# A change to a kernel

A Trainium2 kernel in raw Bass. Each change is traced through the code before it is run; then its result is given, and at the end why.

## The inputs

From the reference program:

~~~python
D_MODEL = 1024
BATCH = 1
SEQ = 512
DEPTH = 1
DEC_BATCH = 1
DEC_SEQ = 32
PAST_LEN = 1024
CHUNK = 64
D_MIX = D_MODEL
D_MLSTM = D_MIX // 2
D_RET = D_MIX - D_MLSTM
H_M = 4
H_R = 4
DH_M = D_MLSTM // H_M
DH_R = D_RET // H_R
D_FF = ((8 * D_MODEL // 3 + 255) // 256) * 256
D_IN = 4 * D_MLSTM + 4 * D_RET + 2 * H_M
ROPE_BASE = 10000.0
EPS = 1e-6
GN_EPS = 1e-5
LOG_GAMMA = np.log(1.0 - 2.0 ** (-5.0 - np.arange(H_R))).astype(np.float32)
kernel_name = "hymba_mlstm_retention_macaron_stream_step"
_drawn_inputs = setup_inputs
def setup_inputs(seed: int = 0) -> dict:
    key = jax.random.key(seed)
    ks = jax.random.split(key, 24)
    nrm = jax.random.normal
    gain = lambda k, d: 1.0 + 0.02 * nrm(k, (DEPTH, d), jnp.float32)
    b_gates = jnp.concatenate([
        0.1 * nrm(ks[10], (DEPTH, H_M), jnp.float32),
        jnp.linspace(3.0, 6.0, H_M, dtype=jnp.float32)[None, :] + 0.1 * nrm(ks[11], (DEPTH, H_M), jnp.float32)], axis=-1)
    return {
        "x_prompt": nrm(ks[0], (BATCH, SEQ, D_MODEL), jnp.float32),
        "x_sample": nrm(ks[1], (DEC_BATCH, DEC_SEQ, D_MODEL), jnp.float32),
        "state_mlstm_C": 0.1 * nrm(ks[2], (DEPTH, DEC_BATCH, H_M, DH_M, DH_M), jnp.float32),
        "state_mlstm_n": 0.1 * nrm(ks[3], (DEPTH, DEC_BATCH, H_M, DH_M), jnp.float32),
        "state_mlstm_m": 0.5 * nrm(ks[4], (DEPTH, DEC_BATCH, H_M), jnp.float32),
        "state_ret_R": 0.1 * nrm(ks[5], (DEPTH, DEC_BATCH, H_R, DH_R, DH_R), jnp.float32),
        "g_ffn1": gain(ks[6], D_MODEL),
        "w_ffn1_gate": nrm(ks[7], (DEPTH, D_MODEL, D_FF), jnp.float32) * D_MODEL ** -0.5,
        "w_ffn1_up": nrm(ks[8], (DEPTH, D_MODEL, D_FF), jnp.float32) * D_MODEL ** -0.5,
        "w_ffn1_down": nrm(ks[9], (DEPTH, D_FF, D_MODEL), jnp.float32) * D_FF ** -0.5,
        "g_mix": gain(ks[12], D_MODEL),
        "w_in": nrm(ks[13], (DEPTH, D_MODEL, D_IN), jnp.float32) * D_MODEL ** -0.5,
        "b_gates": b_gates,
        "g_gn_mlstm": gain(ks[14], D_MLSTM),
        "g_gn_ret": gain(ks[15], D_RET),
        "w_out": nrm(ks[16], (DEPTH, D_MIX, D_MODEL), jnp.float32) * D_MIX ** -0.5,
        "g_ffn2": gain(ks[17], D_MODEL),
        "w_ffn2_gate": nrm(ks[18], (DEPTH, D_MODEL, D_FF), jnp.float32) * D_MODEL ** -0.5,
        "w_ffn2_up": nrm(ks[19], (DEPTH, D_MODEL, D_FF), jnp.float32) * D_MODEL ** -0.5,
        "w_ffn2_down": nrm(ks[20], (DEPTH, D_FF, D_MODEL), jnp.float32) * D_FF ** -0.5,
        "g_final": 1.0 + 0.02 * nrm(ks[21], (D_MODEL,), jnp.float32),
    }
def setup_inputs(seed=0):
    import zlib
    import numpy as np
    out = dict(_drawn_inputs(seed))
    spreads = {}
    factors = {'g_ffn1': 3.336, 'g_gn_mlstm': 8.0, 'g_gn_ret': 7.545, 'g_ffn2': 8.0, 'g_final': 2.743}
    for name, (base, spread) in spreads.items():
        noise = np.random.default_rng([zlib.crc32(name.encode()), seed]).standard_normal(out[name].shape)
        drawn = base * np.exp(spread * noise) if base else spread * noise
        out[name] = __import__('jax').numpy.asarray(drawn.astype(out[name].dtype))
    for name, factor in factors.items():
        out[name] = (out[name] * factor).astype(out[name].dtype)
    return out
~~~

## The kernel

This version passes the check below. Parts that the changes do not touch are left out, as marked.

~~~python
from contextlib import ExitStack
import numpy as np
import concourse.bass as bass
from concourse import mybir
ALU = mybir.AluOpType
ACT = mybir.ActivationFunctionType
F32 = mybir.dt.float32
F32R = mybir.dt.float32r
P = 128
H = 4
EPS = 1e-6
GN_EPS = 1e-5
# ... lines 13 to 15 left out
def shape_tables(tp, ts):
    t = tp + ts
    half = P // 2
# ... lines 19 to 30 left out
    cols = [np.concatenate([cos, cos]), np.concatenate([sin, -sin]), *decay, *cross, tail, tail_s]
# ... lines 32 to 34 left out
def hybrid_trunk_step(nc, x_prompt, x_sample, state_mlstm_C, state_mlstm_n, state_mlstm_m, state_ret_R,
# ... lines 36 to 39 left out
    TP, D = x_prompt.shape[1], x_prompt.shape[2]
    TS = x_sample.shape[1]
    T = TP + TS
    TH = T // 2
    DT = D // P
    F = w_ffn1_gate.shape[2]
    FT = F // P
    NC = TP // P
    CH = [slice(c * P, (c + 1) * P) for c in range(NC)] + [slice(TP, T)]
    V1 = P + 1
    assert D == 8 * P and T % 2 == 0 and TH <= 512 and TP == 512 and TS == 32
    STD = 4
# ... lines 52 to 54 left out
    UNITS_F, TILES_F = 2 * STD + 4 * DT, 2 * STD + 2 * DT
# ... lines 56 to 58 left out
    U_OUT = U_IN + 8 * H
    U_F2 = U_OUT + DT
# ... lines 61 to 68 stand in the diff
    T_F1 = 0
    T_GATE = T_F1 + TILES_F
# ... lines 71 to 74 left out
    T_DOWN = [[t + 2 * STD + DT * c for c in range(2)] for t in T_STD]
# ... lines 76 to 100 left out
    with ExitStack() as ctx:
        at = {"next": -(-nc.sbuf_base // 32) * 32}
        def sb(name, shape, dt=F32):
            handle = nc.alloc_sbuf_tensor_at(name, shape, dt, offset=at["next"])
            at["next"] += -(-int(np.prod(shape[1:])) * 4 // 32) * 32
            return handle
        def sem(name):
            return ctx.enter_context(nc.semaphore(name))
        xT = sb("xT", [P, DT, T])
        w_raw = sb("w_raw", [P, RAW, DT, P])
        w_hi = sb("w_hi", [P, 4, DT, P], F32R)
        w_lo = sb("w_lo", [P, 4, DT, P], F32R)
# ... lines 113 to 115 left out
        sq_sum, ident = sum_ident[:, 0:T], sum_ident[:, T:T + P]
        ones = sb("ones", [P, P])
        gains = sb("gains", [P, 5 * DT])
# ... lines 119 to 122 left out
        G_FFN1, G_MIX, G_FFN2, G_FINAL, G_GN = (DT * n for n in range(5))
        xg_region = at["next"]
        xg_hi = sb("xg_hi", [P, DT, T], F32R)
        xg_lo = sb("xg_lo", [P, DT, T], F32R)
        xg_end = at["next"]
        at["next"] = xg_region
        y_tok = sb("y_tok", [P, NC + 1, D])
        x_gain = sb("x_gain", [P, 2, T])
        rms_tok = sb("rms_tok", [P, 2, NC + 1])
# ... lines 132 to 140 stand in the diff
        h_lo = sb("h_lo", [P, FC[0], T], F32R)
        gate_n = sq
# ... lines 143 to 146 left out
        kept_region = at["next"]
        kept = sb("kept", [P, 2, 4, TH])
# ... lines 149 to 154 stand in the diff
        assert at["next"] <= ffn_end
        at["next"] = xg_region
        x_late_hi = sb("x_late_hi", [P, 4, KH, TH], F32R)
        x_late_lo = sb("x_late_lo", [P, 4, KH, TH], F32R)
        assert at["next"] <= xg_end
        at["next"] = h_region + STD * T * 4
        x_hat = sb("x_hat", [P, DT, T])
        assert at["next"] <= h_region + FC[0] * T * 4
        at["next"] = h_region + (FC[0] + STD) * T * 4
# ... lines 164 to 216 left out
        dense = [ctx.enter_context(nc.psum_tensor(f"dense{n}", [P, 2, 512], F32)) for n in range(2)]
        X = ctx.enter_context(nc.psum_tensor("core_banks", [P, 4, 512], F32))
        def bank_of(t):
            return dense[(t - (t > T_OUT + 2)) % 2]
        def mixed(c, cols=slice(0, P)):
# ... lines 222 to 242 left out
        def pair_banks(e):
            return dense[e][:, 0, 0:TH], dense[e][:, 1, 0:TH], X[:, e, 0:TH]
# ... lines 245 to 250 left out
        X_NEEDS = (4, 9, 10, 8, 11, 12, 8)
        def halves(tile):
# ... lines 253 to 261 stand in the diff
        w_loaded = [sem(f"w_loaded{n}") for n in range(RAW)]
        gates_loaded = sem("gates_loaded")
        gate_slots_zeroed = sem("gate_slots_zeroed")
        w_hi_ready = sem("w_hi_ready")
        w_lo_ready = sem("w_lo_ready")
# ... lines 267 to 273 stand in the diff
        sq_added = sem("sq_added")
        xg_hi_ready = sem("xg_hi_ready")
# ... lines 276 to 313 left out
        y_ready = sem("y_ready")
# ... lines 315 to 326 left out
        block_loaded = [[sem(f"block_loaded{e}_{o}") if o in (0, 1, 3, 4, 5) else None for o in range(BLOCKS)] for e in range(2)]
        block_summed = [[sem(f"block_summed{e}_{o}") if o in (1, 4) else None for o in range(BLOCKS)] for e in range(2)]
# ... lines 329 to 345 left out
        def chained(eng, s):
# ... lines 347 to 349 left out
                ins.then_inc(s, 1)
                eng.wait_ge(s, count[0])
# ... lines 352 to 380 stand in the diff
            def load(i, s, step, source, nk):
                if s >= RAW:
                    sp.wait_ge(w_lo_ready, s - RAW + 1 + step * i)
                sp.dma_start(w_raw[:, s % RAW, 0:nk, :], source).then_inc(w_loaded[s % RAW], 16)
            def load_pair(n, p, w):
# ... lines 386 to 389 left out
                for o, view in blocks:
                    if p - 2 in PAIRS[p >= PAIRS[1][0]]:
                        sp.wait_ge(block_lo, BLOCKS * (P_ - 2) + o + 1)
                    elif e == 0:
                        if p == 0:
                            sp.wait_ge(unit_done, U_STD[n] + 1)
                        else:
                            sp.wait_ge(block_lo, BLOCKS * (P_ - 2) + o + 1)
                    else:
                        sp.wait_ge(w_lo_ready, units_before(n, 0 if p == 1 else 1))
                    sp.dma_start(source(e, o), view).then_inc(block_loaded[e][o], 16)
            def load_down(n, c, u, w):
# ... lines 402 to 404 left out
                if u < RAW:
                    P_ = pair_index(n, PAIRS[c][-1])
                    sp.wait_ge(block_lo, BLOCKS * P_ + (2, BLOCKS, 6, 6)[s % RAW])
                load(0, s, 0, w[:, F0[c] + a:F0[c] + b, j * P:(j + 1) * P], b - a)
            def ffn(n, w_gate, w_up, w_down):
                gate_v, up_v, down_v = w_rows(w_gate), w_rows(w_up), w_rows(w_down)
                for u in range(0 if n else 2, 2 * STD):
                    load(0, U_STD[n] + u, 0, (gate_v, up_v)[u % 2][:, :, (u // 2) * P:(u // 2 + 1) * P], DT)
                    if n == 0 and u == 3:
                        sp.dma_start(w_gates[:, :, :], w_rows(w_in)[:, :, 8 * H * P:8 * H * P + 2 * H]).then_inc(gates_loaded, 16)
                for c in range(2):
                    for p in PAIRS[c]:
                        if p != PAIRS[1][0]:
                            load_pair(n, p, (gate_v, up_v)[p % 2])
                    for u in range(2 * DT):
                        load_down(n, c, u, down_v)
                        if c == 0 and u == RAW - 1:
                            load_pair(n, PAIRS[1][0], gate_v)
# ... lines 423 to 440 left out
            for state, C_out, n_out, R_out in ((state_p, C_prompt, n_prompt, R_prompt), (state_s, C_sample, n_sample, R_sample)):
                sp.dma_start(C_out[0, 0].rearrange("h d e -> d h e"), state[:, 0:H, 0:P]).then_inc(stored, 16)
                sp.dma_start(R_out[0, 0].rearrange("h d e -> d h e"), state[:, H:2 * H, 0:P]).then_inc(stored, 16)
                for hh in range(H):
                    sp.dma_start(n_out[0, 0, hh].rearrange("(d a) -> d a", a=1), state[:, hh, P:V1]).then_inc(stored, 16)
                stores += 2 + H
            for out_m, t in ((m_prompt, M_OUT), (m_sample, M_OUT + 1)):
                sp.dma_start(out_m[0, 0].rearrange("(h a) -> h a", a=1), row_small[:, t:t + 1]).then_inc(stored, 16)
                stores += 1
            sp.wait_ge(stored, 16 * stores)
            ffn(1, w_ffn2_gate, w_ffn2_up, w_ffn2_down)
            for c in (2, 3, NC, 0, 1):
                sp.wait_ge(y_done[c], 1)
                if c < NC:
                    sp.dma_start(y_prompt[0, CH[c], :], y_tok[:, c, :]).then_inc(stored, 16)
                else:
                    sp.dma_start(y_sample[0, :, :], y_tok[0:TS, c, :]).then_inc(stored, 16)
            sp.wait_ge(stored, 16 * (stores + NC + 1))
        @block.tensor
        def _(pe):
            KEEP_WARM = 6
            def product(s, out, x_hi, x_lo, kts, start, stop, slot_k0=0, ready=None):
                for n, kt in enumerate(kts):
                    if ready is not None:
                        ready(kt)
                    k = kt - slot_k0
                    passes = [(w_hi, x_hi), (w_hi, x_lo), (w_lo, x_hi)]
                    for m, (w, x) in enumerate(passes):
                        for half in range(2):
                            last = nc.tensor.matmul(
                                out[:, half, 0:TH], w[:, s % 4, k, :], x(kt)[:, half * TH:(half + 1) * TH],
                                start=start and n == 0 and m == 0, stop=stop and n == len(kts) - 1 and m == 2)
                return last
            def gates_product(kts, start, stop):
                for n, kt in enumerate(kts):
                    xg_ready(1)(kt)
                    for m, x in enumerate(xg):
                        for half in range(2):
                            last = nc.tensor.matmul(
# ... lines 480 to 491 stand in the diff
                if n:
                    pe.wait_ge(sq_added, DT * n)
                else:
                    pe.wait_ge(x_sums_spread, NC + 1)
                for half in range(2):
                    last = nc.tensor.matmul(X[:, half, 0:TH], ones[:, :], sq_sum[:, half * TH:(half + 1) * TH], start=True, stop=True)
                last.then_inc(norm_sums, 1)
            def xg_ready(n):
                return lambda kt: pe.wait_ge(xg_lo_ready, DT * n + kt + 1)
            def ffn(n, norm):
                plain(n, norm)
                for c in range(2):
                    for p in PAIRS[c]:
                        pair(n, c, p)
                    down(n, c)
# ... lines 507 to 518 stand in the diff
                    else:
                        product(s, bank_of(t), *xg, range(DT), True, True).then_inc(unit_done, 1)
            def pair(n, c, p):
# ... lines 522 to 524 left out
                for o in range(BLOCKS):
                    if o == 0:
                        if p - 2 not in PAIRS[c]:
                            pe.wait_ge(evicted, (T_STD[n] + 2 * STD if c == 0 else T_DOWN[n][0] + DT) - 1 + e)
# ... lines 529 to 575 left out
            def turn_out(i, j):
# ... lines 577 to 582 left out
                nc.tensor.transpose(X[0:TS, b + 1, 0:P], x_gain[:, j % 2, TP:T], ident[:, :]).then_inc(out_turned, 1)
            def last_tile(s, t):
                for part, cols in enumerate(LAST_COLS):
                    for u, (a, b) in enumerate(DOWN_K[1]):
                        if part == 0:
                            pe.wait_ge(w_lo_ready, s + u + 1)
# ... lines 589 to 598 left out
            def turn_last(part):
# ... lines 600 to 602 left out
                for c in LAST_CHUNKS[part]:
                    n = P if c < NC else TS
                    nc.tensor.matmul(X[0:n, 0, c:c + 1], sq_sum[:, CH[c]], ones[:, 0:1], start=True, stop=False)
                    last = nc.tensor.matmul(X[0:n, 0, c:c + 1], sq[:, CH[c]], ones[:, 0:1], start=False, stop=True)
                last.then_inc(final_sums, 1)
                pe.wait_ge(x_gained, DT + part)
                j = DT - 1
                for c in LAST_CHUNKS[part]:
# ... lines 611 to 636 stand in the diff
            def step_scores(h):
                if h < H:
# ... lines 639 to 645 left out
                if h:
                    pe.wait_ge(y_ready, h)
# ... lines 648 to 749 left out
            for j in range(3):
                product(U_OUT + j, out_tile(j), y_hi, y_lo, [DT - 1], False, True).then_inc(unit_done, 1)
            for j in range(3, DT):
                pe.wait_ge(w_lo_ready, U_OUT + j + 1)
# ... lines 754 to 757 left out
                product(U_OUT + j, out_tile(j), y_hi, y_lo, range(DT), True, True).then_inc(unit_done, 1)
            ffn(1, 2)
        @block.scalar
        def _(act):
            link = chained(act, act_step)
            def split_hi(i, s, step):
                if s >= U_END:
                    return
                if s == U_GATE:
                    act.wait_ge(gates_loaded, 16 * 4)
                    act.wait_ge(gate_slots_zeroed, 1)
                    for n in range(2):
                        last = nc.scalar.activation(w_hi[:, s % 4, :, 32 * n:32 * n + H], w_gates[:, :, H * n:H * (n + 1)], ACT.Copy)
                    last.then_inc(w_hi_ready, 1)
                    return
                loads = len([m for m in range(s % RAW, s + 1, RAW) if m != U_GATE])
                act.wait_ge(w_loaded[s % RAW], 16 * loads + 16 // RAW * step * i)
                raw = w_raw[:, s % RAW, 0:k_tiles(s), :]
                unit = down_unit(s)
                if unit is not None and unit[2] < 4:
                    act.wait_ge(product_done, BLOCKS * pair_index(unit[0], PAIRS[unit[1]][-1]) + min(2 * unit[2] + 2, BLOCKS))
                elif s >= 4:
                    act.wait_ge(unit_done, s - 3 + step * i)
                nc.scalar.activation(w_hi[:, s % 4, 0:k_tiles(s), :], raw, ACT.Copy).then_inc(w_hi_ready, 1)
            def square(j, norm):
                act.wait_ge(sq_added, DT * (norm - 1) + j)
                nc.scalar.activation(sq[:, :], xT[:, j, :], ACT.Square).then_inc(sq_ready, 1)
# ... lines 785 to 791 stand in the diff
                act.wait_ge(norm_sums, n + 1)
                nc.scalar.activation(rstd[:, :].rearrange("p (a b) -> p a b", a=2), X[:, 0:2, 0:TH], ACT.Sqrt, scale=1.0 / D,
                                     bias=eps[:, :]).then_inc(norm_root, 1)
            def ffn(n, norm):
                plain(n, norm)
                for c in range(2):
                    if c == 0:
                        first_pair(n)
                    else:
                        block_to_hi(n, PAIRS[1][0], BLOCKS - 1)
                    for p in PAIRS[c][1:] if c == 0 else PAIRS[c]:
                        pair(n, c, p)
                    Q = pair_index(n, PAIRS[c][-1]) // 2
                    pair_h_to_hi(c, PAIRS[c][-1], Q, 1)
                    pair_h_to_hi(c, PAIRS[c][-1], Q, 0)
                    down(n, c)
            def block_to_hi(n, p, o):
# ... lines 809 to 816 left out
                if p == PAIRS[c][0]:
                    act.wait_ge(unit_done, units_before(n, c) - 3 + o // 2)
                else:
                    act.wait_ge(product_done, BLOCKS * (P_ - 1) + o + 1)
                nc.scalar.activation(block_of(w_hi, n, o), source(e, o), ACT.Copy).then_inc(block_hi, 1)
# ... lines 822 to 881 left out
                    if e == 1 and o == 5:
                        silu_last(n, p - 1, Q)
# ... lines 884 to 891 stand in the diff
                        block_to_hi(n, 0, 2 * (u - 5))
                        block_to_hi(n, 0, 2 * (u - 5) + 1)
# ... lines 894 to 898 left out
                    if u % 2 == 0:
                        if n or j:
# ... lines 901 to 907 stand in the diff
                    for u in range(2):
                        k = 2 * j + u
                        if c == 1 or k + 2 < 2 * DT:
                            split_hi(0, U_DOWN[n][c] + k + 2, 0)
# ... lines 912 to 915 left out
                    if c == 0:
                        continue
# ... lines 918 to 921 left out
                    if n == 0:
                        normed_hi(0, j, T_DOWN[n][c] + j, G_MIX, 0)
                    else:
# ... lines 925 to 931 stand in the diff
                cols, chunks = LAST_COLS[part], LAST_CHUNKS[part]
                act.wait_ge(last_part_taken, part + 1)
                act.wait_ge(out_turned, DT - 2)
                nc.scalar.activation(x_gain[:, (DT - 1) % 2, cols], xT[:, DT - 1, cols], ACT.Copy,
                                     scale=gains[:, G_FINAL + DT - 1:G_FINAL + DT]).then_inc(x_gained, 1)
                act.wait_ge(final_sums, part + 1)
                a = chunks[0]
                last = nc.scalar.activation(rms_tok[:, 0, a:a + 2], X[:, 0, a:a + 2], ACT.Sqrt, scale=1.0 / D, bias=eps[:, :])
                if NC in chunks:
                    last = nc.scalar.activation(rms_tok[0:TS, 0, NC:NC + 1], X[0:TS, 0, NC:NC + 1], ACT.Sqrt, scale=1.0 / D,
                                                bias=eps[0:TS, :])
                last.then_inc(final_root, 1)
                act.wait_ge(final_rstd, part + 1)
                act.wait_ge(out_taken, DT + part)
# ... lines 946 to 970 stand in the diff
                if h:
                    act.wait_ge(mixed_done, h)
# ... lines 973 to 976 left out
                if h >= H:
                    nc.scalar.activation(k_tail[:, 0:NC, :], X[:, 0, :].rearrange("p (c d) -> p c d", c=NC), ACT.Copy,
# ... lines 979 to 981 left out
            def step_gate(h):
                act.wait_ge(evicted, T_IN + 4 * h + 4)
                if h:
                    act.wait_ge(y_ready, h)
# ... lines 986 to 996 left out
            def step_y(h):
                act.wait_ge(y_ready, h + 1)
                nc.scalar.activation(y_hi(h), y_f[:, :], ACT.Copy).then_inc(y_hi_ready, 1)
# ... lines 1000 to 1024 left out
            for h in range(2 * H):
                for u in range(4):
# ... lines 1027 to 1032 left out
                    if h == 0 and u == 2:
# ... lines 1034 to 1038 left out
                        cols = X[:, 2, 0:(NC + 1) * 64].rearrange("p (c q) -> p c q", q=64)
# ... lines 1040 to 1064 left out
        def _(dve):
            link = chained(dve, dve_step)
            def split_lo(i, s, step):
                if s >= U_END:
                    return
                dve.wait_ge(w_hi_ready, s + 1 + step * i)
                if s == U_GATE:
                    for n in range(2):
                        last = nc.vector.tensor_tensor(w_hi[:, s % 4, :, 64 + 32 * n:64 + 32 * n + H], w_gates[:, :, H * n:H * (n + 1)],
                                                       w_hi[:, s % 4, :, 32 * n:32 * n + H].bitcast(F32), ALU.subtract)
                    last.then_inc(w_lo_ready, 1)
                    return
                nk = k_tiles(s)
                nc.vector.tensor_tensor(w_lo[:, s % 4, 0:nk, :], w_raw[:, s % RAW, 0:nk, :],
                                        w_hi[:, s % 4, 0:nk, :].bitcast(F32), ALU.subtract).then_inc(w_lo_ready, 1)
            def normed_lo(i, j, norm, g, step):
                dve.wait_ge(xg_hi_ready, DT * norm + j + 1 + step * i)
                nc.vector.scalar_tensor_tensor(
                    xg_lo[:, j + step * i, :], xT[:, j + step * i, :], gains[:, bass.ds(g + j + step * i, 1)],
                    xg_hi[:, j + step * i, :].bitcast(F32), ALU.mult, ALU.subtract).then_inc(xg_lo_ready, 1)
# ... lines 1085 to 1088 left out
            def take_out(i, j):
                dve.wait_ge(out_turned, j + 1 + 2 * i)
                b = 2 * (j % 2)
                cols = bass.ds((j + 2 * i) * P, P)
                nc.vector.tensor_copy(y_tok[:, 0:NC, cols], X[:, b, :].rearrange("p (c d) -> p c d", c=NC))
                nc.vector.tensor_copy(y_tok[0:TS, NC, cols], X[0:TS, b + 1, 0:P]).then_inc(out_taken, 1)
            def ffn(n, norm):
                plain(n, norm)
                for c in range(2):
                    if c == 0:
                        first_pair(n)
                    else:
                        block_to_lo(n, PAIRS[1][0], BLOCKS - 1)
                    for p in PAIRS[c][1:] if c == 0 else PAIRS[c]:
                        pair(n, c, p)
                    last = PAIRS[c][-1]
                    Q = pair_index(n, last) // 2
                    up_last(n, last, Q)
                    pair_h_to_lo(c, last, Q, 1)
                    pair_h_to_lo(c, last, Q, 0)
                    down(n, c, norm)
# ... lines 1110 to 1250 left out
            def plain(n, norm):
                for u in range(2 * STD):
# ... lines 1253 to 1269 left out
                        sum_t2(n, 0)
                    if u == 6:
# ... lines 1272 to 1278 stand in the diff
                        if u == 6:
                            sum_t4(n, 0)
# ... lines 1281 to 1283 left out
                    dve.wait_ge(unit_done, s + 1)
                    if u % 2 == 0:
                        if n or j:
                            dve.wait_ge(silu_ready, STD * n + j)
                        nc.vector.tensor_tensor(split_cols(gate_n[:, :]), halves(bank_of(t)), split_cols(rstd[:, :]),
                                                ALU.mult).then_inc(evicted, 1)
                    else:
                        dve.wait_ge(silu_scaled, STD * n + j + 1)
                        if n or j:
                            dve.wait_ge(h_lo_ready, STD * n + j)
                        nc.vector.tensor_tensor(split_cols(h_f[:, :]), halves(bank_of(t)), split_cols(gate_r[:, :]),
                                                ALU.mult).then_inc(evicted, 1)
            def down(n, c, norm):
                for j in range(DT):
# ... lines 1298 to 1320 left out
                    nc.vector.tensor_tensor(sq[:, :], xT[:, j, :], xT[:, j, :], ALU.mult).then_inc(sq_ready, 1)
# ... lines 1322 to 1325 left out
            def add_residual(s, unit_step, i, j, tile, factor, step):
                dve.wait_ge(unit_done, s + 1 + unit_step * i)
                x = split_cols(xT[:, j + step * i, :])
                nc.vector.scalar_tensor_tensor(x, halves(tile), factor, x, ALU.mult, ALU.add).then_inc(evicted, 1)
            def last_part(part, tile):
                cols, chunks, j = LAST_COLS[part], LAST_CHUNKS[part], DT - 1
                dve.wait_ge(last_part_done, part + 1)
                nc.vector.scalar_tensor_tensor(xT[:, j, cols], tile[:, part, 0:cols.stop - cols.start], 0.5, xT[:, j, cols],
                                               ALU.mult, ALU.add).then_inc(last_part_taken, 1)
                dve.wait_ge(last_part_taken, part + 1)
                dve.wait_ge(sq_added, DT * 3 - 1)
                nc.vector.tensor_tensor(sq[:, cols], xT[:, j, cols], xT[:, j, cols], ALU.mult).then_inc(sq_ready, 1)
# ... lines 1338 to 1352 left out
                dve.wait_ge(out_taken, DT + part)
                for c in (a, NC) if NC in chunks else (a,):
# ... lines 1355 to 1373 stand in the diff
                    return nc.vector.tensor_tensor(split_cols(out), halves(bank_of(t)), split_cols(rstd[:, :]), ALU.mult)
                return nc.vector.scalar_tensor_tensor(split_cols(out), halves(bank_of(t)), scale, split_cols(rstd[:, :]),
# ... lines 1376 to 1387 left out
            def gate_rows_start():
                dve.wait_ge(unit_done, U_GATE + 1)
# ... lines 1390 to 1399 left out
                nc.vector.scalar_tensor_tensor(rows[:, F_ROW, :], rows[:, F_ROW, :], row_small[:, 1:2], rows[:, LF_ROW, :],
                                               ALU.add, ALU.add).then_inc(gates_biased, 1)
# ... lines 1402 to 1443 left out
            def step_states(h):
# ... lines 1445 to 1447 left out
                add = lambda c: X[:, 0 if c < 3 else 1, (c % 3) * V1:(c % 3 + 1) * V1]
# ... lines 1449 to 1561 left out
        def _(pool):
# ... lines 1563 to 1570 left out
            def add_square(i, j, norm, step, reset=False):
# ... lines 1572 to 1577 left out
                nc.gpsimd.tensor_tensor(sq_sum[:, :], sq_sum[:, :], sq[:, :], ALU.add).then_inc(sq_added, 1)
            def add_blocks(n, p, w):
# ... lines 1580 to 1583 left out
                nc.gpsimd.dma_start(source(e, 1), quarter(0, 0), accum_op=ALU.add).then_inc(block_summed[e][1], 16)
                pool.wait_ge(block_loaded[e][4], 16 * (P_ // 2 + 1))
                nc.gpsimd.dma_start(source(e, 4), quarter(1, 1), accum_op=ALU.add).then_inc(block_summed[e][4], 16)
            def ffn(n, norm, w_gate, w_up):
                for j in range(STD):
                    if j == 0:
                        pool.wait_ge(rstd_ready, norm + 1)
                    if j == 2:
                        add_blocks(n, 0, w_gate)
                    pool.wait_ge(silu_ready, STD * n + j + 1)
                    nc.gpsimd.tensor_tensor(gate_r[:, :], gate_s[:, :], rstd[:, :], ALU.mult).then_inc(silu_scaled, 1)
                    if j == STD - 1:
                        add_blocks(n, 1, w_up)
                    pool.wait_ge(h_hi_ready, STD * n + j + 1)
                    nc.gpsimd.tensor_tensor(h_lo[:, j, :], h_f[:, :], h_hi[:, j, :].bitcast(F32), ALU.subtract)\
                        .then_inc(h_lo_ready, 1)
                for p in range(2, NP):
                    add_blocks(n, p, (w_gate, w_up)[p % 2])
                pool.wait_ge(pair_h_lo, NP * (n + 1))
                for j in range(DT - n):
                    add_square(0, j, norm + 1, 0, reset=j == 0)
                    if n == 0 and j == DT - 2:
# ... lines 1606 to 1620 stand in the diff
            link(triangle(mask[:, :], [[1, P]], ALU.is_ge, -1e30, mult=-1))
            link(nc.gpsimd.memset(sel[:, :, :], 1.0))
# ... lines 1623 to 1654 left out
            def step_y_lo(h):
                pool.wait_ge(y_hi_ready, h + 1)
                nc.gpsimd.tensor_tensor(y_lo(h), y_f[:, :], y_hi(h).bitcast(F32), ALU.subtract).then_inc(y_lo_ready, 1)
# ... lines 1658 to 1701 left out
~~~

## The check

Each version is built for the chip and then run in the instruction-level simulator with its race detector on. The run must end, and the outputs must be finite and agree with the reference within bounds. A version can fail by a data race, a semaphore race, a deadlock, NaN or inf, wrong values, a read of memory that it has not written, or a refusal by the build. The simulator fills memory that was never written with NaN and refuses most reads of bytes that still belong to an earlier tile. The race detector takes semaphore waits and drains, with what follows from them, as order. Queue order serves between TensorE's matmuls and transposes, except in the row-tile case below; on another engine it does not order a compute instruction's write after an earlier compute instruction's read, whatever the distance. It also counts as data races, when nothing orders them, two engines on one PSUM bank and 32-partition quadrant, reads included; two matmuls from different row tiles of one tiling mode into one bank and quadrant; and two Pool instructions in which different Q7 cores both read or both write the same 16 partitions, the cores being counted from each operand's start partition. A wait on an engine's compute instruction covers its earlier compute instructions. Most reads of SBUF or PSUM bytes last written under another tensor's name are refused, padding included.

## Change 1, to the kernel above

~~~diff
--- before.py
+++ after.py
@@ -61,8 +61,15 @@
     U_END = U_F2 + UNITS_F
     U_STD = (U_F1, U_F2)
     U_DOWN = [[u + 2 * STD + 2 * DT * c for c in range(2)] for u in U_STD]
-    X_ORDER = (0, 1, NC, 2, 3)
-    X_PIECES = [(c, half) for c in X_ORDER for half in ((0, 1) if c < NC else (0,))]
+    LEFT, RIGHT = range(2)
+    X_LANDS = [(c, LEFT) for c in range(NC + 1)] + [(c, RIGHT) for c in (0, 1, NC, 2, 3)]
+    X_MOVED = {piece: n + 1 for n, piece in enumerate(X_LANDS)}
+    X_BY_ACT = ((2, RIGHT), (3, RIGHT))
+    X_BY_DVE = [piece for piece in X_LANDS if piece not in X_BY_ACT]
+    X_TAKEN = {piece: n + 1 for n, piece in enumerate(X_BY_DVE)}
+    SQUARES_ACT = [(c, LEFT) for c in range(NC)] + [(NC, LEFT), (NC, RIGHT), (0, RIGHT), (2, RIGHT)]
+    SQUARES_DVE = [(1, RIGHT), (3, RIGHT)]
+    X_COLS = [slice(0, D // 2), slice(D // 2, D)]
     LAST_CHUNKS = [(2, 3, NC), (0, 1)]
     LAST_COLS = [slice(2 * P, T), slice(0, 2 * P)]
     RAW = 4
@@ -132,9 +139,10 @@
         assert at["next"] <= xg_end
         at["next"] = stage_region = xg_end
         x_tok = sb("x_tok", [P, NC + 1, D])
-        gain_rows = sb("gain_rows", [5 * DT, P])
-        x_squared = sb("x_squared", [P, D])
-        x_sums = sb("x_sums", [P, NC + 1])
+        gain_first = sb("gain_first", [DT, P])
+        x_squared = sb("x_squared", [P, 2, NC + 1, D // 2])
+        x_sums = sb("x_sums", [P, 2, NC + 1])
+        x_total = sb("x_total", [P, NC + 1])
         at["next"] = stage_region
         h_region = at["next"]
         h_hi = sb("h_hi", [P, FC[0], T], F32R)
@@ -149,6 +157,8 @@
         pair_gate = sq, rstd
         pair_h = h_f, sq_sum
         ffn_end = at["next"]
+        at["next"] = kept_region
+        gain_rows = sb("gain_rows", [4 * DT, P])
         at["next"] = kept_region + 4 * TH * 4
         gate_s = sb("gate_s", [P, T])
         gate_r = sb("gate_r", [P, T])
@@ -253,9 +263,12 @@
             return tile[:, :, 0:TH]
         def split_cols(ap):
             return ap.rearrange("p (a b) -> p a b", a=2)
-        x_loaded = [sem(f"x_loaded{c}") for c in range(NC + 1)]
-        x_end_loaded = sem("x_end_loaded")
+        x_loaded = [[sem(f"x_loaded{c}_{half}") for half in range(2)] for c in range(NC + 1)]
+        first_gains_loaded = sem("first_gains_loaded")
         gains_loaded = sem("gains_loaded")
+        half_loaded = sem("half_loaded")
+        half_hi = sem("half_hi")
+        half_lo = sem("half_lo")
         consts_ready = sem("consts_ready")
         gains_ready = sem("gains_ready")
         gains_moved = sem("gains_moved")
@@ -267,7 +280,10 @@
         unit_done = sem("unit_done")
         x_moved = sem("x_moved")
         x_taken = sem("x_taken")
+        x_taken_act = sem("x_taken_act")
         x_summed = sem("x_summed")
+        x_summed_dve = sem("x_summed_dve")
+        x_totalled = sem("x_totalled")
         x_sums_spread = sem("x_sums_spread")
         evicted = sem("evicted")
         sq_ready = sem("sq_ready")
@@ -352,29 +368,34 @@
             return link
         def w_rows(w):
             return w[0].rearrange("(k p) n -> p k n", p=P)
+        def x_bank(c, half):
+            if c == NC:
+                return dense[1][:, 1, half * P:(half + 1) * P]
+            return X[:, c, :] if c < 3 else dense[1][:, 0, :]
+        def x_piece(c, half):
+            tiles = x_bank(c, half).rearrange("p (k d) -> p k d", k=DT // 2)
+            return xT[:, half * DT // 2:(half + 1) * DT // 2, CH[c]], tiles
         block = ctx.enter_context(nc.Block())
         @block.sync
         def _(sp):
-            def load_x(c):
-                if c == NC - 1:
-                    sp.dma_start(x_tok[:, c, 0:D // 2], x_prompt[0, CH[c], 0:D // 2]).then_inc(x_loaded[c], 16)
-                    sp.dma_start(x_tok[:, c, D // 2:D], x_prompt[0, CH[c], D // 2:D]).then_inc(x_end_loaded, 16)
-                elif c < NC:
-                    sp.dma_start(x_tok[:, c, :], x_prompt[0, CH[c], :]).then_inc(x_loaded[c], 16)
+            def load_x(c, half):
+                cols = X_COLS[half]
+                if c < NC:
+                    sp.dma_start(x_tok[:, c, cols], x_prompt[0, CH[c], cols]).then_inc(x_loaded[c][half], 16)
                 else:
-                    sp.dma_start(x_tok[0:TS, c, :], x_sample[0, :, :]).then_inc(x_loaded[c], 16)
-            load_x(0)
-            load_x(1)
-            load_x(NC)
-            load_x(2)
-            sp.dma_start(w_raw[:, 0, :, :], w_rows(w_ffn1_gate)[:, :, 0:P]).then_inc(w_loaded[0], 16)
-            for n, g in enumerate((g_ffn1, g_mix, g_ffn2)):
+                    sp.dma_start(x_tok[0:TS, c, cols], x_sample[0, :, cols]).then_inc(x_loaded[c][half], 16)
+            for c, half in X_LANDS[:NC + 1]:
+                load_x(c, half)
+            sp.dma_start(w_raw[:, 0, 0:DT // 2, :], w_rows(w_ffn1_gate)[:, 0:DT // 2, 0:P]).then_inc(half_loaded, 16)
+            for c, half in X_LANDS[NC + 1:]:
+                load_x(c, half)
+            sp.dma_start(w_raw[:, 0, DT // 2:DT, :], w_rows(w_ffn1_gate)[:, DT // 2:DT, 0:P]).then_inc(w_loaded[0], 16)
+            sp.dma_start(w_raw[:, 1, :, :], w_rows(w_ffn1_up)[:, :, 0:P]).then_inc(w_loaded[1], 16)
+            for n, g in enumerate((g_mix, g_ffn2)):
                 sp.dma_start(gain_rows[n * DT:(n + 1) * DT, :], g[0].rearrange("(k p) -> k p", p=P)).then_inc(gains_loaded, 16)
-            sp.dma_start(gain_rows[G_FINAL:G_FINAL + DT, :], g_final.rearrange("(k p) -> k p", p=P)).then_inc(gains_loaded, 16)
-            sp.dma_start(gain_rows[G_GN:G_GN + H, :], g_gn_mlstm[0].rearrange("(k p) -> k p", p=P)).then_inc(gains_loaded, 16)
-            sp.dma_start(gain_rows[G_GN + H:G_GN + 2 * H, :], g_gn_ret[0].rearrange("(k p) -> k p", p=P)).then_inc(gains_loaded, 16)
-            load_x(3)
-            sp.dma_start(w_raw[:, 1, :, :], w_rows(w_ffn1_up)[:, :, 0:P]).then_inc(w_loaded[1], 16)
+            sp.dma_start(gain_rows[2 * DT:3 * DT, :], g_final.rearrange("(k p) -> k p", p=P)).then_inc(gains_loaded, 16)
+            sp.dma_start(gain_rows[3 * DT:3 * DT + H, :], g_gn_mlstm[0].rearrange("(k p) -> k p", p=P)).then_inc(gains_loaded, 16)
+            sp.dma_start(gain_rows[3 * DT + H:4 * DT, :], g_gn_ret[0].rearrange("(k p) -> k p", p=P)).then_inc(gains_loaded, 16)
             sp.dma_start(row_small[:, 0:1], b_gates[0, 0:H].rearrange("(h a) -> h a", a=1)).then_inc(gates_loaded, 16)
             sp.dma_start(row_small[:, 1:2], b_gates[0, H:2 * H].rearrange("(h a) -> h a", a=1)).then_inc(gates_loaded, 16)
             sp.dma_start(row_small[:, 2:3], state_mlstm_m[0, 0].rearrange("(h a) -> h a", a=1)).then_inc(gates_loaded, 16)
@@ -480,12 +501,11 @@
                                 bank_of(T_GATE)[:, half, 0:TH], w_hi[:, U_GATE % 4, kt, :], x(kt)[:, half * TH:(half + 1) * TH],
                                 start=start and n == 0 and m == 0, stop=stop and n == len(kts) - 1 and m == 1)
                 return last
-            SUMS_K = (5, 5, 6)
+            SUMS_K = (4, 5, 6)
             xg = (lambda kt: xg_hi[:, kt, :]), (lambda kt: xg_lo[:, kt, :])
             h_halves = (lambda kt: h_hi[:, kt, :]), (lambda kt: h_lo[:, kt, :])
             def tile_free(t, i=0, step=0):
                 if t < 2:
-                    pe.wait_ge(x_taken, len(X_PIECES) - 2 * (1 - t))
                     return
                 pe.wait_ge(evicted, t - 1 + step * i)
             def norm_sums_of(n):
@@ -507,12 +527,22 @@
             def plain(n, norm):
                 for u in range(2 * STD):
                     s, t = U_STD[n] + u, T_STD[n] + u
+                    if n == 0 and u == 0:
+                        first_unit()
+                        continue
                     pe.wait_ge(w_lo_ready, s + 1)
                     tile_free(t)
-                    if u == 0:
+                    if n == 0 and u == 1:
+                        product(s, bank_of(t), *xg, range(SUMS_K[0]), True, False)
+                        norm_sums_of(0)
+                        product(s, bank_of(t), *xg, range(SUMS_K[0], DT), False, True).then_inc(unit_done, 1)
+                    elif n == 0 and u == 2:
+                        pe.wait_ge(gains_loaded, 16 * 5)
+                        nc.tensor.transpose(X[:, 3, DT:5 * DT], gain_rows[:, :], ident[0:4 * DT, 0:4 * DT]).then_inc(gains_moved, 1)
+                        product(s, bank_of(t), *xg, range(DT), True, True).then_inc(unit_done, 1)
+                    elif u == 0:
                         product(s, bank_of(t), *xg, range(SUMS_K[norm]), True, False, ready=xg_ready(norm))
-                        if n:
-                            pe.wait_ge(y_ready, 2 * H)
+                        pe.wait_ge(y_ready, 2 * H)
                         norm_sums_of(norm)
                         product(s, bank_of(t), *xg, range(SUMS_K[norm], DT), False, True, ready=xg_ready(norm))\
                             .then_inc(unit_done, 1)
@@ -611,26 +641,35 @@
                     out = X[:, 2, CH[c]] if c < NC else X[0:TS, 3, 0:P]
                     last = nc.tensor.transpose(out, x_gain[:, j % 2, CH[c]], ident[:, :])
                 last.then_inc(out_turned, 1)
+            def turn_x(c, half):
+                pe.wait_ge(x_loaded[c][half], 16)
+                if half == RIGHT:
+                    pe.wait_ge(x_taken, X_TAKEN[(c, LEFT)])
+                r = P if c < NC else TS
+                for k in range(DT // 2):
+                    j = half * DT // 2 + k
+                    last = nc.tensor.transpose(x_bank(c, half)[:, k * r:(k + 1) * r], x_tok[0:r, c, j * P:(j + 1) * P], ident[0:r, 0:r])
+                last.then_inc(x_moved, 1)
+            def first_unit():
+                pieces = iter(X_LANDS)
+                for _ in range(NC + 1):
+                    turn_x(*next(pieces))
+                pe.wait_ge(gains_ready, 1)
+                for _ in range(KEEP_WARM):
+                    nc.tensor.transpose(X[:, 3, 0:P], x_tok[:, 0, 0:P], ident[:, :])
+                turn_x(*next(pieces))
+                pe.wait_ge(half_lo, 1)
+                for kt in range(DT):
+                    if kt == DT // 2:
+                        pe.wait_ge(w_lo_ready, 1)
+                    last = product(0, bank_of(0), *xg, [kt], kt == 0, kt == DT - 1, ready=xg_ready(0))
+                    for _ in range((1, 2, 1, 0, 0, 0, 0, 0)[kt]):
+                        turn_x(*next(pieces))
+                last.then_inc(unit_done, 1)
             pe.wait_ge(consts_ready, 2)
-            for c, half in X_PIECES:
-                if (c, half) == (NC - 1, 0):
-                    pe.wait_ge(gains_loaded, 16 * 6)
-                    nc.tensor.transpose(X[:, 3, 0:5 * DT], gain_rows[:, :], ident[0:5 * DT, 0:5 * DT]).then_inc(gains_moved, 1)
-                pe.wait_ge(x_end_loaded if (c, half) == (NC - 1, 1) else x_loaded[c], 16)
-                if c == NC:
-                    for j in range(DT):
-                        last = nc.tensor.transpose(X[:, 2, j * TS:(j + 1) * TS], x_tok[0:TS, c, j * P:(j + 1) * P],
-                                                   ident[0:TS, 0:TS])
-                else:
-                    if c >= 2:
-                        pe.wait_ge(x_taken, X_PIECES.index((c - 2, half)) + 1)
-                    for k in range(DT // 2):
-                        j = half * DT // 2 + k
-                        last = nc.tensor.transpose(dense[c % 2][:, half, k * P:(k + 1) * P], x_tok[:, c, j * P:(j + 1) * P],
-                                                   ident[:, :])
-                last.then_inc(x_moved, 1)
-            for _ in range(KEEP_WARM):
-                nc.tensor.transpose(X[:, 1, 0:P], x_tok[:, 0, 0:P], ident[:, :])
+            pe.wait_ge(first_gains_loaded, 16)
+            nc.tensor.transpose(X[:, 3, 0:DT], gain_first[:, :], ident[0:DT, 0:DT]).then_inc(gains_moved, 1)
+            ffn(0, 0)
             ffn(0, 0)
             def p(h, what, cols):
                 return projected(h, what)[:, cols]
@@ -785,7 +824,7 @@
             def normed_hi(i, j, t, g, step):
                 if t is not None:
                     act.wait_ge(evicted, t + 1 + step * i)
-                act.wait_ge(gains_ready, 1)
+                act.wait_ge(gains_ready, 1 if t is None else 2)
                 nc.scalar.activation(xg_hi[:, j + step * i, :], xT[:, j + step * i, :], ACT.Copy,
                                      scale=gains[:, bass.ds(g + j + step * i, 1)]).then_inc(xg_hi_ready, 1)
             def root(n):
@@ -884,8 +923,14 @@
             def plain(n, norm):
                 for u in range(2 * STD):
                     s, t, j = U_STD[n] + u, T_STD[n] + u, u // 2
-                    if u + 2 < 2 * STD:
+                    if n == 0 and u == 0:
                         split_hi(0, s + 2, 0)
+                        split_hi(0, s + 3, 0)
+                    elif u + 2 < 2 * STD and (n or u > 1):
+                        split_hi(0, s + 2, 0)
+                    if n == 0 and u == 2:
+                        act.wait_ge(gains_moved, 2)
+                        nc.scalar.activation(gains[:, DT:5 * DT], X[:, 3, DT:5 * DT], ACT.Copy).then_inc(gains_ready, 1)
                     if u in (4, 5, 6):
                         x_to_hi(n, u - 4)
                     if u >= 5:
@@ -901,7 +946,6 @@
                             act.wait_ge(silu_scaled, STD * n + j)
                         nc.scalar.activation(gate_s[:, :], gate_n[:, :], ACT.Silu).then_inc(silu_ready, 1)
                     else:
-                        act.wait_ge(gains_ready, 1)
                         nc.scalar.activation(h_hi[:, j, :], h_f[:, :], ACT.Copy).then_inc(h_hi_ready, 1)
             def down(n, c):
                 for j in range(DT):
@@ -925,7 +969,7 @@
                         act.wait_ge(evicted, T_DOWN[n][c] + j + 1)
                         if j >= 2:
                             act.wait_ge(out_turned, j - 1)
-                        act.wait_ge(gains_ready, 1)
+                        act.wait_ge(gains_ready, 2)
                         nc.scalar.activation(x_gain[:, j % 2, :], xT[:, j, :], ACT.Copy,
                                              scale=gains[:, G_FINAL + j:G_FINAL + j + 1]).then_inc(x_gained, 1)
             def last_part(part):
@@ -946,25 +990,38 @@
                 c = chunks[1]
                 nc.scalar.activation(y_tok[:, c, :], y_tok[:, c, :], ACT.Copy, scale=rms_tok[:, 1, c:c + 1])\
                     .then_inc(y_done[c], 1)
+            def square_x(c, half):
+                act.wait_ge(x_loaded[c][half], 16)
+                r = P if c < NC else TS
+                nc.scalar.activation(x_squared[0:r, half, c, :], x_tok[0:r, c, X_COLS[half]], ACT.Square,
+                                     accum_out=x_sums[0:r, half, c:c + 1]).then_inc(x_summed, 1)
+            nc.scalar.dma_start(gain_first[:, :], g_ffn1[0].rearrange("(k p) -> k p", p=P)).then_inc(first_gains_loaded, 16)
             act.wait_ge(consts_ready, 2)
             link(nc.scalar.activation(unused[:, :], eps[:, :], ACT.Square))
-            for n, c in enumerate(X_ORDER):
-                act.wait_ge(x_loaded[c], 16)
-                if c == NC - 1:
-                    act.wait_ge(x_end_loaded, 16)
-                if n:
-                    act.wait_ge(x_summed, n)
-                r = P if c < NC else TS
-                nc.scalar.activation(x_squared[0:r, :], x_tok[0:r, c, :], ACT.Square, accum_out=x_sums[0:r, c:c + 1])\
-                    .then_inc(x_summed, 1)
-                if c == 2:
-                    split_hi(0, 0, 0)
-            act.wait_ge(gains_moved, 1)
-            nc.scalar.activation(gains[:, :], X[:, 3, 0:5 * DT], ACT.Copy).then_inc(gains_ready, 1)
-            for j in range(DT):
-                act.wait_ge(x_taken, len(X_PIECES) - (j < DT // 2))
+            for c in range(NC):
+                square_x(c, LEFT)
+                if c == 0:
+                    act.wait_ge(gains_moved, 1)
+                    nc.scalar.activation(gains[:, 0:DT], X[:, 3, 0:DT], ACT.Copy).then_inc(gains_ready, 1)
+            act.wait_ge(half_loaded, 16)
+            nc.scalar.activation(w_hi[:, 0, 0:DT // 2, :], w_raw[:, 0, 0:DT // 2, :], ACT.Copy).then_inc(half_hi, 1)
+            act.wait_ge(x_taken, NC + 1)
+            for j in range(DT // 2):
+                normed_hi(0, j, None, G_FFN1, 0)
+            for piece in X_BY_ACT:
+                act.wait_ge(x_moved, X_MOVED[piece])
+                out, tiles = x_piece(*piece)
+                nc.scalar.activation(out, tiles, ACT.Copy).then_inc(x_taken_act, 1)
+            act.wait_ge(w_loaded[0], 16)
+            nc.scalar.activation(w_hi[:, 0, DT // 2:DT, :], w_raw[:, 0, DT // 2:DT, :], ACT.Copy).then_inc(w_hi_ready, 1)
+            act.wait_ge(x_taken, len(X_BY_DVE))
+            act.wait_ge(x_taken_act, len(X_BY_ACT))
+            for j in range(DT // 2, DT):
                 normed_hi(0, j, None, G_FFN1, 0)
             split_hi(0, 1, 0)
+            for c, half in SQUARES_ACT[NC:]:
+                square_x(c, half)
+            ffn(0, 0)
             ffn(0, 0)
             def step_values(h):
                 act.wait_ge(scores_done, h + 1)
@@ -1272,7 +1329,10 @@
                         x_to_lo(n, 1)
                     if u == 7:
                         x_to_lo(n, 2)
-                    if u + 2 < 2 * STD:
+                    if n == 0 and u == 0:
+                        split_lo(0, s + 2, 0)
+                        split_lo(0, s + 3, 0)
+                    elif u + 2 < 2 * STD and (n or u > 1):
                         split_lo(0, s + 2, 0)
                     if u >= 5:
                         block_to_lo(n, 0, 2 * (u - 5))
@@ -1355,19 +1415,27 @@
                     n = P if c < NC else TS
                     nc.vector.tensor_scalar(y_tok[0:n, c, :], y_tok[0:n, c, :], rms_tok[0:n, 1, c:c + 1], None, ALU.mult)\
                         .then_inc(y_done[c], 1)
-            for n, (c, half) in enumerate(X_PIECES):
-                dve.wait_ge(x_moved, n + 1)
-                if c < NC:
-                    tiles = dense[c % 2][:, half, :].rearrange("p (k d) -> p k d", d=P)
-                    a = half * DT // 2
-                    nc.vector.tensor_copy(xT[:, a:a + DT // 2, CH[c]], tiles).then_inc(x_taken, 1)
-                else:
-                    tiles = X[:, 2, 0:DT * TS].rearrange("p (k d) -> p k d", d=TS)
-                    nc.vector.tensor_copy(xT[:, :, CH[c]], tiles).then_inc(x_taken, 1)
-            for j in range(DT):
+            def take_x(piece):
+                dve.wait_ge(x_moved, X_MOVED[piece])
+                out, tiles = x_piece(*piece)
+                nc.vector.tensor_copy(out, tiles).then_inc(x_taken, 1)
+            for piece in X_BY_DVE[:NC + 1]:
+                take_x(piece)
+            normed_lo(0, 0, 0, G_FFN1, 0)
+            normed_lo(0, 1, 0, G_FFN1, 0)
+            take_x((0, RIGHT))
+            normed_lo(0, 2, 0, G_FFN1, 0)
+            take_x((1, RIGHT))
+            take_x((NC, RIGHT))
+            for j in range(3, DT):
                 normed_lo(0, j, 0, G_FFN1, 0)
             dve.wait_ge(w_lo_ready, 1)
             split_lo(0, 1, 0)
+            for c, half in SQUARES_DVE:
+                x = x_tok[:, c, X_COLS[half]]
+                nc.vector.tensor_tensor_reduce(x_squared[:, half, c, :], x, x, 1.0, 0.0, ALU.mult, ALU.add,
+                                               x_sums[:, half, c:c + 1]).then_inc(x_summed_dve, 1)
+            ffn(0, 0)
             ffn(0, 0)
             def take(t, out, scale=None):
                 if scale is None:
@@ -1606,15 +1674,25 @@
                         pool.wait_ge(unit_done, U_GATE - 3)
                         nc.gpsimd.memset(w_hi[:, U_GATE % 4, :, :].bitcast(F32), 0.0).then_inc(gate_slots_zeroed, 1)
             link(nc.gpsimd.memset(sq_sum[:, :], 0.0))
-            for n, c in enumerate(X_ORDER):
+            pool.wait_ge(half_hi, 1)
+            nc.gpsimd.tensor_tensor(w_lo[:, 0, 0:DT // 2, :], w_raw[:, 0, 0:DT // 2, :], w_hi[:, 0, 0:DT // 2, :].bitcast(F32),
+                                    ALU.subtract).then_inc(half_lo, 1)
+            pool.wait_ge(w_hi_ready, 1)
+            nc.gpsimd.tensor_tensor(w_lo[:, 0, DT // 2:DT, :], w_raw[:, 0, DT // 2:DT, :],
+                                    w_hi[:, 0, DT // 2:DT, :].bitcast(F32), ALU.subtract).then_inc(w_lo_ready, 1)
+            for n, c in enumerate((NC, 0, 2, 1, 3)):
                 r = P if c < NC else TS
-                pool.wait_ge(x_summed, n + 1)
-                nc.gpsimd.tensor_scalar(sq_sum[0:r, CH[c]], ident[0:r, 0:r], x_sums[0:r, c:c + 1], None, ALU.mult)\
+                if (c, RIGHT) in SQUARES_ACT:
+                    pool.wait_ge(x_summed, SQUARES_ACT.index((c, RIGHT)) + 1)
+                else:
+                    pool.wait_ge(x_summed, SQUARES_ACT.index((c, LEFT)) + 1)
+                    pool.wait_ge(x_summed_dve, SQUARES_DVE.index((c, RIGHT)) + 1)
+                nc.gpsimd.tensor_tensor(x_total[0:r, c:c + 1], x_sums[0:r, LEFT, c:c + 1], x_sums[0:r, RIGHT, c:c + 1], ALU.add)\
+                    .then_inc(x_totalled, 1)
+                pool.wait_ge(x_totalled, n + 1)
+                nc.gpsimd.tensor_scalar(sq_sum[0:r, CH[c]], ident[0:r, 0:r], x_total[0:r, c:c + 1], None, ALU.mult)\
                     .then_inc(x_sums_spread, 1)
-                if c == 2:
-                    pool.wait_ge(w_hi_ready, 1)
-                    nc.gpsimd.tensor_tensor(w_lo[:, 0, :, :], w_raw[:, 0, :, :], w_hi[:, 0, :, :].bitcast(F32), ALU.subtract)\
-                        .then_inc(w_lo_ready, 1)
+            ffn(0, 0, w_ffn1_gate, w_ffn1_up)
             ffn(0, 0, w_ffn1_gate, w_ffn1_up)
             pool.wait_ge(unit_done, U_GATE)
             link(nc.gpsimd.memset(mask[:, :], 0.0))
~~~

### Trace

1. Hunks in order.
- Constants: `X_LANDS` (10 half pieces), `X_MOVED`, `X_TAKEN`, and the squares lists.
- SBUF: `gain_first`, a larger `x_squared`, two-half `x_sums`, and `x_total` in the stage region. `gain_rows` shrinks to 32 rows at `kept_region`.
- Semaphores: per-half `x_loaded`, plus `first_gains_loaded`, `half_loaded`, `half_hi`, `half_lo`, `x_taken_act`, `x_summed_dve`, `x_totalled`.
- SP: half-piece loads of x, and `w_raw` slot 0 in two halves.
- PE: `SUMS_K[0]` 5→4, `tile_free`, branches in `plain`, `turn_x`, `first_unit`; then `+ffn(0, 0)` above the unchanged `ffn(0, 0)`.
- ACT: a gains count of 2, splits moved in `plain`, a new prologue, then `+ffn(0, 0)` above the old call.
- DVE: the same split move, `take_x`, `tensor_tensor_reduce` squares, then `+ffn(0, 0)`.
- Pool: two half subtractions, the totals, then `+ffn(0, 0, w_ffn1_gate, w_ffn1_up)`.

2. SBUF. `x_tok` is 5·1024·4 = 20480 bytes and starts at `stage_region`. `at["next"] = stage_region` followed by `h_region = at["next"]` puts `h_hi` on the same bytes. One tile of `h_hi` is 544·4 = 2176 bytes. The stage grows to about 41.6 KB. The printed lines do not give `FC[0]`, so its full distance to `kept_region` is not totalled here.

3. Does the prologue deadlock? PE turns five LEFT pieces (`x_moved` 5). Before them it turned `gain_first` into X bank 3, and ACT copies that out after its first square, so `gains_ready` reaches 1. KEEP_WARM then writes bank 3 behind `pe.wait_ge(gains_ready, 1)`. Piece 6 is (0, RIGHT). It waits `x_taken` ≥ 1, which the first LEFT take meets. `half_lo` comes from Pool after ACT's half split, which waits for `half_loaded`.

4. The kt loop. kt 0 needs `xg_lo_ready` 1, and (1, RIGHT) is then turned. kt 1 needs 2, then (NC, RIGHT) and (2, RIGHT) are turned. kt 2 needs 3; DVE takes (0, RIGHT), already moved, before `normed_lo` 2. The (3, RIGHT) piece follows. kt 3 needs 4; DVE first takes (1, RIGHT) and (NC, RIGHT), moved at counts 7 and 8. ACT takes counts 9 and 10, then splits the second weight half, and Pool raises `w_lo_ready` to 1. kt 4 to 7 follow ACT's waits for `x_taken` 8 and `x_taken_act` 2. Every wait traced here is met by work that does not stand behind it, so all ten pieces turn once and there is no cycle.

5. Does unit 1 overwrite dense[1] too soon, now that `tile_free` returns at once for t < 2? Pieces 3 and NC sit there. PE has already waited `xg_lo_ready` 8, which follows `xg_hi_ready` 8, which follows ACT's waits for every take. That chain orders dense[1]. It also orders X banks 0 and 1 before `norm_sums_of(0)`, which in addition waits `x_sums_spread` ≥ 5.

6. Totals on Pool. The order is NC, 0, 2, 1, 3. `SQUARES_ACT.index((NC, RIGHT))` + 1 = 6, (0, RIGHT) is 7, (2, RIGHT) is 8. Chunks 1 and 3 wait for their LEFT count and for `x_summed_dve` 1 and 2. Each `x_total` column has its own wait, `x_totalled` ≥ n+1. For NC only 32 rows are written and only 32 are read.

7. Gains. At u = 2 PE writes `X[:, 3, DT:5 * DT]`, 32 columns, from the 32 written rows of `gain_rows`, after 16·5 of `gains_loaded`; five DMAs are issued. ACT waits `gains_moved` 2 and copies them. The G_MIX users wait `gains_ready` 2. This is consistent.

8. The call lines. Is the doubled `ffn(0, 0)` an effect of how the diff is displayed? The PE hunk header says 35 new lines. The count is 3 context, 9 in `turn_x`, 16 in `first_unit`, 1 context, then the wait, the transpose and `+ffn(0, 0)`, and 3 context, which gives 35 only with the added call. The old side is 7 context and 19 removed, 26 as headed, so the old file had one call. The ACT hunk's 38 also includes the added call. Four engines therefore run the first FFN twice. No printed hunk adds a second SP weight stream; SP's call for the first FFN lies in lines left out and unchanged.

9. What gates the second call? All waits are absolute: `pe.wait_ge(x_loaded[c][half], 16)`, `pe.wait_ge(x_taken, X_TAKEN[(c, LEFT)])`, `pe.wait_ge(gains_ready, 1)`, `pe.wait_ge(half_lo, 1)`. Nothing clears these semaphores, so all of them already hold. PE does not hang at the start of the repeat. It enters `plain(0, 0)`, meets `n == 0 and u == 0`, and runs `first_unit()` again.

10. The first trip of that repeat is `turn_x(0, LEFT)`. It transposes `x_tok[0:r, c, j * P:(j + 1) * P]` for j = 0 to 3, which is bytes 0 to 2047 of `x_tok` in each partition. These bytes belong to `h_hi[:, 0, :]` (0 to 2175). During the first call ACT ran `nc.scalar.activation(h_hi[:, j, :], h_f[:, :], ACT.Copy)` with j = 0 over them. The down product in PE's first pass consumes h, so the write is done before PE gets here. The bytes were last written under the name `h_hi`, and nothing reloads `x_tok`. The read is refused.

11. Does a race come earlier on PE? The piece goes to `X[:, 0, :]`, whose pair readers precede the h tiles that the down product consumed. A conflict does follow at (3, LEFT). It writes `dense[1][:, 0, :]`, while the last down tile is t = 8 + 8 + 7 = 23, also dense[1]. DVE's eviction of that tile is not awaited by anything in `first_unit`. That is a PSUM data race, but it is issued after the refused read.

12. Do other engines reach their repeat earlier? DVE's last down step waits for unit 23 and its eviction. ACT's `normed_hi` in `down` waits `evicted`. Pool's `add_square` follows DVE's squares. PE finishes its own first pass before any of these, so its x_tok read comes first. Later the repeat would run the FFN's residual additions again and overrun the counters that the four engines' `ffn` calls raise, giving wrong sums even if it ran on.

13. Weighing. The new prologue traces cleanly. The repeated call is certain on every schedule, and its first data access reads `x_tok` over live `h_hi` bytes. The dense[1] race of step 11 is second, and a race report could displace the refused read. The forecast is a refused read of another tensor's data at the start of the second `ffn(0, 0)`.

Verdict before the run: it reads memory that it has not written, or goes out of bounds (chance of passing: 4 in 100).

### Result

The version failed with a data race.

~~~text
PsumBankConflict: PSUM bank conflict (core 0): DVE READ(dense1) and the earlier PE WRITE(dense1) both use PSUM bank 2, partitions 0-31, and nothing orders them: the earlier instruction is PE instruction #3018 and engine DVE is only synchronized with PE instructions through #3002.
Prior Instruction I-4123 :  PE Matmult out=[dt.float32@dense1_set+384:[[1024, 128], [1, 128]]] in=[dt.float32@sum_ident_55_set+544:[[672, 128], [1, 128]], dt.float32@x_tok_67_set+3456:[[5120, 128], [1, 128]]] start_tensor_calc=True stop_tensor_calc=True is_transpose=True tile_size=(128, 128) tile_position=(0, 0)  update:S[x_moved]++1
Current Instruction I-16834 : DVE TensorScalarPtr wait:S[unit_done]>=40 out=[dt.float32@xT_49_set+3808:[[4352, 128], [1, 544]]] in=[dt.float32@dense1_set:[[1024, 128], [512, 2], [1, 272]], 0.5, dt.float32@xT_49_set+3808:[[4352, 128], [1, 544]]] op0=AluOpType.mult reverse0=False op1=AluOpType.add reverse1=False apply_transpose=False is_tensor_scalar_addr=False is_scalar_tensor_tensor=True is_tensor_tensor_scan=False negate_second_output=False  update:S[evicted]++1
~~~

## Trying a fix

Step 11 found this race. PE #3018 is (3, LEFT), j = 3, at `dense1`+384 in the repeated `first_unit()`; DVE's `unit_done` >= 40 is the first FFN's last eviction, ordered only through #3002. Step 8 gives the origin: `+ffn(0, 0)` on four engines.

~~~diff
--- before.py
+++ after.py
@@ -671,5 +671,4 @@
             nc.tensor.transpose(X[:, 3, 0:DT], gain_first[:, :], ident[0:DT, 0:DT]).then_inc(gains_moved, 1)
             ffn(0, 0)
-            ffn(0, 0)
             def p(h, what, cols):
                 return projected(h, what)[:, cols]
@@ -1022,5 +1021,4 @@
             for c, half in SQUARES_ACT[NC:]:
                 square_x(c, half)
-            ffn(0, 0)
             ffn(0, 0)
             def step_values(h):
@@ -1437,5 +1435,4 @@
                                                x_sums[:, half, c:c + 1]).then_inc(x_summed_dve, 1)
             ffn(0, 0)
-            ffn(0, 0)
             def take(t, out, scale=None):
                 if scale is None:
@@ -1694,5 +1691,4 @@
                     .then_inc(x_sums_spread, 1)
             ffn(0, 0, w_ffn1_gate, w_ffn1_up)
-            ffn(0, 0, w_ffn1_gate, w_ffn1_up)
             pool.wait_ge(unit_done, U_GATE)
             link(nc.gpsimd.memset(mask[:, :], 0.0))
~~~

With one call per engine, no second `first_unit()` writes `dense[1]` beside the last eviction, and the counts again match SP's single weight stream: 2 * STD + 4 * DT = 40 units. The new prologue, halves and totals stay. The remaining risk is a fault after the first FFN that the stop hid, such as a user of the later gains in left-out lines; the printed users wait for `gains_ready` 2, so a pass is expected. Chance of passing: 89 in 100.

The patched version passed the check.

The pass confirms that the doubled call was the fault. The patch cures it by removing four call lines; it gives up no overlap and no other part of the change. The patched version was not run on a chip. "the printed users wait for `gains_ready` 2" is false of direct waits: `normed_lo` waits `xg_hi_ready`, and ACT's `last_part` waits `last_part_taken` and `out_turned`. Both are still ordered behind it, `normed_lo` through the wait in `normed_hi` and `last_part` through ACT's own earlier waits. "SP's single weight stream" is likely, but SP's call for the first FFN is in left-out lines.

## Why change 1 failed

The check states the rule: two engines on one PSUM bank and 32-partition quadrant race unless ordered. Before the change each piece of x was turned once, ahead of the single `ffn(0, 0)`, so no turn could meet a down tile's eviction.

A chip would be harmed too (not run). The Trainium skill's page on PSUM says that a TensorE write and a VectorE read together on one bank and quadrant raise an error and mostly return wrong data. Even without overlap, the transposes can replace the sum before it is added.

The trace in hindsight. Step 13 went wrong in ranking: "The forecast is a refused read". Steps 8, 9 and 11 had the doubled call, the satisfied waits and the race. Step 11 put it second, as "issued after the refused read". That assumed the checker would stop at the first stale `x_tok` read in PE order. The printed check gives no precedence between a race and a refused read, and the run reported no refusal, though the PE instruction it names is a later `x_tok` read of the same repeat. Step 10's "The read is refused" is thus not borne out by the run. Why no refusal came is not shown.

Since the missing edge from DVE to PE was already established, the race deserved at least equal rank.

Step 12 also slips: DVE's last down step waits for unit 39, `unit_done` 40; 23 is the tile number. Its claim that PE's `x_tok` read comes before the others' repeats does not decide which report appears.

The patched version has neither the race nor the stale read, because `x_tok` is turned only once, before `h_hi` is written.

To carry over. When a change leaves a phase called twice, test its absolute semaphore waits on the second trip, and check every PSUM bank and quadrant it rewrites against the other engines' reads and writes there in the first trip. Do not rank a proven missing edge below a stale read merely because the read is issued first on one engine: the check refuses most such reads, not all.
